# A change to a kernel

A Trainium2 kernel in Tile. Each change is traced through the code before it is run; then its result is given, and at the end why.

## The inputs

From the reference program:

~~~python
D_MODEL = 1024
BATCH = 1
SEQ = 512
DEPTH = 2
CHUNK = 64
Q_BLOCK = 128
N_HEADS = 4
HEAD_DIM = 128
BRANCH_W = N_HEADS * HEAD_DIM
RET_DK = HEAD_DIM
RET_DV = HEAD_DIM
GLA_DK = HEAD_DIM // 2
GLA_DV = HEAD_DIM
GLA_LOWRANK = 16
GLA_TAU = 16.0
FOX_D = HEAD_DIM
N_BRANCH = 3
D_FF = 2816
CONV_W = 3
ROPE_BASE = 10000.0
EPS = 1e-6
IN_SPLITS = (
    N_HEADS * RET_DK, N_HEADS * RET_DK, N_HEADS * RET_DV, N_HEADS * RET_DV,
    N_HEADS * GLA_DK, N_HEADS * GLA_DK, N_HEADS * GLA_DV, GLA_LOWRANK, N_HEADS * GLA_DV,
    N_HEADS * FOX_D, N_HEADS * FOX_D, N_HEADS * FOX_D, N_HEADS,
)
IN_W = sum(IN_SPLITS)
F32 = jnp.float32
N_MIXERS = 2
POOL_WINDOWS = (2, 4, 8, 16)
N_POOL_GROUPS = len(POOL_WINDOWS)
POOL_GROUP_DIM = D_MODEL // N_POOL_GROUPS
HEAD_DIM_2 = 64
N_HEADS_2 = D_MODEL // HEAD_DIM_2
D_ATTN = N_HEADS_2 * HEAD_DIM_2
ATTN_PATTERNS = ((128, 1), (512, 4), (2048, 16))
N_ATTN_GROUPS = len(ATTN_PATTERNS)
ROPE_THETA = 10000.0
NEG_INF = -1e30
def setup_inputs(seed=0):
    out = dict(first_inputs(seed))
    for name, value in second_inputs(seed + 1).items():
        if name != "x":
            out[name + "_2"] = value
    return out
def setup_inputs(seed=0):
    import zlib
    import numpy as np
    out = dict(_drawn_inputs(seed))
    spreads = {}
    factors = {'norm1_g': 4.917,
     'norm2_g': 5.738,
     'b_gla_a': 6.53,
     'b_fox_f': 6.911,
     'ret_norm_g': 8.0,
     'gla_norm_g': 8.0,
     'q_norm_g': 8.0,
     'k_norm_g': 8.0,
     'b_mg': 8.0,
     'b_conv': 8.0,
     'norm_mix_2': 8.0,
     'norm_ffn_2': 8.0,
     'pool_scale_2': 8.0,
     'attn_w_qkv_2': 3.392,
     'attn_w_out_2': 3.322}
    for name, (base, spread) in spreads.items():
        noise = np.random.default_rng([zlib.crc32(name.encode()), seed]).standard_normal(out[name].shape)
        drawn = base * np.exp(spread * noise) if base else spread * noise
        out[name] = jnp.asarray(drawn.astype(out[name].dtype))
    for name, factor in factors.items():
        out[name] = (out[name] * factor).astype(out[name].dtype)
    return out
~~~

## The kernel

This version passes the check below. Parts that the changes do not touch are left out, as marked.

~~~python
import math
from contextlib import ExitStack
import numpy as np
import concourse.bass as bass
import concourse.tile as tile
from concourse import mybir
from concourse.masks import make_identity
F32 = mybir.dt.float32
F32R = mybir.dt.float32r
AF = mybir.ActivationFunctionType
ALU = mybir.AluOpType
AX = mybir.AxisListType
# ... lines 13 to 18 left out
LA, LD = 2, 1
NG, NT = 31, 8
NADA = 16 + 4 * (8 + 12)
OFF_IN = dict(rq=0, rk=512, rv=1024, rg=1536, gq=2048, gk=2304, gv=2560, glr=3072, gg=3088, fq=3600, fk=4112, fv=4624, ff=5136)
_PL = dict(n1=8, n2=8, bada=48, retg=4, glag=1, qg=1, kg=1, bmg=24, bconv=22, wc0=22, wc1=22, wc2=22, bfox=1)
# ... lines 24 to 27 left out
        _PO[_k, _l] = _o
        _o += _n
for _k, _n in (("c", 8), ("nmix0", 8), ("nmix1", 8), ("nffn0", 8), ("nffn1", 8), ("nfin", 8), ("pscale", 8)):
    _PO[_k] = _o
# ... lines 32 to 38 stand in the diff
    f = np.float32
    i = np.arange(128)
    j = np.arange(512)
    cst = np.zeros((128, NCST), f)
    neg = f(-1e30)
    cst[:, 128:256] = np.where(i[None, :] >= i[:, None], f(0), neg)
    cst[:, 0:128] = cst[:, 256:384] = np.where(i[:, None] >= i[None, :], f(0), neg)
    cst[:, 384:512] = np.where((i[:, None] >= i[None, :]) & (i[:, None] % 4 == i[None, :] % 4), f(0), neg)
    cst[:, 512:640] = (i[:, None] > i[None, :]) & (i[:, None] // 64 == i[None, :] // 64)
    for n in range(2):
        cst[:, 640 + n] = i // 64 == n
    for r in range(4):
        cst[:, 642 + r] = i // 32 == r
        cst[:, 646 + r] = i % 4 == r
    cst[:, 650] = np.where((i // 32) % 2 == 0, 0.125, 0)
# ... lines 54 to 65 stand in the diff
        c, s = np.cos(ang).astype(f), np.sin(ang).astype(f)
        n = nrow // half
        C = np.concatenate([c] * n, 0)
        Sg = np.concatenate([s] * (n // 2) + [-s] * (n // 2), 0)
        return C, Sg
    C, Sg = rope_tab(64, 128)
    cr = np.concatenate([C, Sg], 1)
    half = 32
    inv = f(1.0) / (f(10000.0) ** (np.arange(0, 64, 2, dtype=f) / f(64)))
    ang = (np.arange(512, dtype=f)[None, :] * inv.astype(f)[:, None]).astype(f)
    c, s = np.cos(ang).astype(f), np.sin(ang).astype(f)
    C = np.concatenate([c] * 4, 0)
    Sg = np.concatenate([s, s, -s, -s], 0)
    perm = (4 * np.arange(128)[None, :] + np.arange(4)[:, None]).reshape(-1)
    cd2 = np.concatenate([C, Sg, C[:, perm], Sg[:, perm]], 1)
    cr2 = np.zeros((128, 8, 128), f)
# ... lines 82 to 84 left out
    for ib in range(4):
        for t in range(128):
            cr2[32 * ib + t // 4, 4 + ib, t] = 1
    return dict(cst=cst, cd=cd, cr=cr, cd2=cd2.astype(f), cr2=cr2.reshape(128, 1024))
def emit(tc, A, log, stop=None, dump=None):
    nc = tc.nc
    ctx = ExitStack()
    sb = ctx.enter_context(tc.tile_pool(name="sb", bufs=1))
# ... lines 93 to 95 left out
    def nm(p):
        uid[0] += 1
        return f"{p}_{uid[0]}"
    def g4(p, dt=F32, shape=(128, 1024)):
        return sb.tile(list(shape), dt, tag="g4", bufs=NG, name=nm(p))
    def t2(p, dt=F32):
        return sb.tile([128, 512], dt, tag="t2", bufs=NT, name=nm(p))
    def c16(p, dt=F32):
        return sb.tile([128, 16], dt, tag="c16", bufs=20, name=nm(p))
    def mmb():
        return pp.tile([128, 512], F32, tag="mm", bufs=5, name=nm("mm"))
    def sdb():
        return pp.tile([128, 512], F32, tag="sd", bufs=3, name=nm("sd"))
    V, ACT, PL, PE = nc.vector, nc.scalar, nc.gpsimd, nc.tensor
# ... lines 110 to 112 left out
    def dmp(name, ap):
        if dump is not None and name in dump:
            nc.sync.dma_start(dump[name], ap)
    par = sb.tile([128, NPAR], F32, name="par")
# ... lines 117 to 124 stand in the diff
    caus = cst[:, 0:128]
    ones = sb.tile([128, 2], F32, name="ones")
    mhalf = sb.tile([128, 16], F32, name="mhalf")
    nc.vector.memset(ones, 1.0)
    nc.vector.memset(mhalf, -0.5)
    one = ones[:, 0:1]
    def pc(key, l=None, i=0, n=1):
        o = _PO[key if l is None else (key, l)] + i
        return par[:, o:o + n]
# ... lines 134 to 140 stand in the diff
            t = g4("w")
            nc.sync.dma_start(t, wall[st["dma"]])
            stage[st["dma"]] = t
            st["dma"] += 1
    def w_hi(c):
        while st["hi"] <= min(c, NCH - 1):
            i = st["hi"]
            w_dma(i)
            his[i] = g4("wh", F32R)
            ACT.copy(his[i], stage[i])
            st["hi"] += 1
    def prep_to(c, eng=None):
# ... lines 153 to 159 stand in the diff
            st["prep"] += 1
    def take(spec):
        i = st["pos"]
        st["pos"] += 1
        log.append(spec)
        c, o = divmod(i, 8)
        prep_to(c + st["la"])
# ... lines 167 to 170 left out
    def tw(t, n=128):
        h, l, o = t
        return h[:, o:o + n], l[:, o:o + n]
    def cols(c0, n=128):
        return ((c0, n, 0),)
    def mm3(ps, t, x, start, stop):
        wh, wl = tw(t)
        xh, xl = x
        PE.matmul(ps, wh, xh, start=start, stop=False)
        PE.matmul(ps, wh, xl, start=False, stop=False)
        PE.matmul(ps, wl, xh, start=False, stop=stop)
# ... lines 182 to 188 left out
    def pump(n=2, ada=True):
        tick[0] += 1
        tick[1] = True
        k = 0
        while k < len(side) and n:
            try:
                r = next(side[k])
            except StopIteration:
                side.pop(k)
                continue
            k += 1
            if r is not False:
                n -= 1
        if ada and adaq:
            try:
                next(adaq[0])
            except StopIteration:
                adaq.pop(0)
        tick[1] = False
# ... lines 208 to 222 stand in the diff
        ps = [mmb() for _ in range(4)]
        kk = 8 // nt
        for k in range(8):
            ts = [take((name, idx, k * 128, c)) for c in cs]
            assert ts[0][0] is ts[-1][0]
            wh, wl = tw(ts[0], ncol)
            for tb in range(4):
                xh, xl = view(k, tb)
                PE.matmul(ps[tb][:, 0:ncol], xh, wh, start=k == 0, stop=False)
                PE.matmul(ps[tb][:, 0:ncol], xl, wh, start=False, stop=False)
# ... lines 233 to 238 left out
    def colsum(out, sq, c0, n):
        p = sdb()
        for i in range(n):
            PE.transpose(p[:, i * 128:(i + 1) * 128], sq[:, c0 + i * 128:c0 + (i + 1) * 128], ident)
        V.tensor_reduce(out, p[:, 0:n * 128].rearrange("p (a b) -> p a b", a=n), axis=AX.X, op=ALU.add)
# ... lines 244 to 246 left out
    def bcast(ps, r, n):
        for i in range(n):
            PE.transpose(ps[:, i * 128:(i + 1) * 128], r[:, i:i + 1].to_broadcast([128, 128]), ident)
# ... lines 250 to 284 left out
    def steps(g, n):
        for _ in range(n):
            next(g, None)
# ... lines 288 to 300 left out
    def upd_sq(upd):
        def f(m, ps):
            upd(m, ps, 0, 512)
            if m == 0:
                sqa["acc"] = sb.tile([128, 512], F32, tag="acc", bufs=1, name=nm("acc"))
# ... lines 306 to 309 left out
                PL.tensor_tensor(sqa["acc"], sqa["acc"], q, op=ALU.add)
        return f
    def boundary(name, idx, nk, k0, xs, upd, norm, cons):
        wt = {m: [take((name, idx, (k0 + k) * 128, cols(m * 128))) for k in range(nk)] for m in (6, 7)}
        pa = {6: mmb(), 7: mmb()}
        pb = {6: sdb(), 7: sdb()}
        sq = {}
        def half(m, ps, a, ka=0, kb=None):
            for k in range(ka, nk if kb is None else kb):
                xh, xl = xs[k]
                mm3(ps[m][:, 0:256], wt[m][k], (xh[:, a:a + 256], xl[:, a:a + 256]), k == 0, k == nk - 1)
        def fin(m, ps, a):
            upd(m, ps[m][:, 0:256], a, a + 256)
            sq[m, a] = t2("sqh")
            ACT.activation(sq[m, a][:, 0:256], x[m][:, a:a + 256], AF.Square)
        def tot(a):
            V.tensor_tensor(sqa["acc"][:, a:a + 256], sqa["acc"][:, a:a + 256], sq[6, a][:, 0:256], op=ALU.add)
            V.tensor_tensor(sqa["acc"][:, a:a + 256], sqa["acc"][:, a:a + 256], sq[7, a][:, 0:256], op=ALU.add)
        def sums(a):
            r = c16("rs")
# ... lines 330 to 353 stand in the diff
        fin(7, pb, 256)
        xdone()
# ... lines 356 to 361 stand in the diff
        def grp(k, a):
            for j in range(4):
# ... lines 364 to 370 stand in the diff
        for k in range(4, 7):
            grp(k, 0)
        bB = sdb()
# ... lines 374 to 379 stand in the diff
        for j in range(4):
            evacs[j](ps[j])
        pump()
    hview = lambda k, j, a: (h[k][:, 0, a:a + 256], h[k][:, 1, a:a + 256])
    modc = {}
    cact = sb.tile([128, 8], F32, name="cact")
    def ada_gen():
# ... lines 387 to 394 left out
        def fin(l, g, acc):
            mc = modc[l][:, 4 * g:4 * g + 4]
            colsum(mc, acc, 0, 4)
            V.tensor_tensor(mc, mc, pc("bada", l, 4 * g, 4), op=ALU.add)
            done.add((l, g))
        late = None
        for n, (l, g) in enumerate(seq):
            if l not in modc:
                modc[l] = sb.tile([128, 48], F32, tag="modc", bufs=2, name=nm("modc"))
            acc = sb.tile([128, 512], F32, tag="adaacc", bufs=2, name=nm("adaacc"))
            for cc in range(4):
# ... lines 406 to 409 left out
                for j in range(2):
                    kk = 2 * cc + j
# ... lines 412 to 428 left out
    def mod_norm(l, which, gkey):
        def f():
            need_mod(l, range(6 * which, 6 * which + 4))
            ab = c16("ab")
# ... lines 433 to 448 left out
    def rope_evac(dst, C, Sg):
        def f(m, ps):
            a, b = t2("ra"), t2("rb")
# ... lines 452 to 454 left out
            PL.tensor_tensor(dst, a, b, op=ALU.add)
        return f
    hx = lambda: xs_of(h)
    def attention1(l, group1):
        F = Flags()
        rgs = [g4("rgs", shape=(128, 2, 512)) for _ in range(2)]
# ... lines 461 to 479 stand in the diff
        tview = lambda k, tb: (h[k][:, 0, tb * 128:(tb + 1) * 128], h[k][:, 1, tb * 128:(tb + 1) * 128])
        W = ("w_in", (l,))
        hg = c16("hg")
        V.tensor_scalar(hg[:, 0:4], pc("retg", l, 0, 4), 0.5, None, op0=ALU.mult)
        V.tensor_scalar(hg[:, 4:5], pc("glag", l), 0.5, None, op0=ALU.mult)
        V.tensor_scalar(hg[:, 5:6], pc("qg", l), 128 ** -0.5, None, op0=ALU.mult)
        hb = sb.tile([128, 24], F32, tag="hb", bufs=1, name=nm("hb"))
        V.tensor_scalar(hb, pc("bmg", l, 0, 24), 0.5, None, op0=ALU.mult)
        w2b = sb.tile([17, 256], F32, tag="w2b", bufs=1, name=nm("w2b"))
        nc.sync.dma_start(w2b, A["w2b"][l])
# ... lines 490 to 492 left out
        rv = [g4("rv", shape=(128, 2, 512)) for _ in range(2)]
# ... lines 494 to 506 left out
        def blk3(b4, b2):
            return [b4[:, 0:512], b4[:, 512:896], b2[:, 0:256], b4[:, 896:1024]]
        def scores3():
            p0, p1, p2 = sdb(), sdb(), sdb()
            return [p0[:, 0:512], p1[:, 0:384], p2[:, 0:256], p1[:, 384:512]]
        def norm_out(key, hd, po, gcol, sil):
# ... lines 513 to 523 left out
            pt = sdb()
            for tb in range(4):
                PE.transpose(pt[:, tb * 128:(tb + 1) * 128], o[:, tb * 128:(tb + 1) * 128], ident)
            V.scalar_tensor_tensor(q, pt, gcol, sil, op0=ALU.mult, op1=ALU.mult)
            t = g4("br", F32R, (128, 2, 512))
            split(t, q, PL)
            outs[key, hd] = t
            F.add((key, hd))
            yield
        def ret_gen(hd):
# ... lines 534 to 552 stand in the diff
        gl = {}
        misc = sb.tile([128, 4, 36], F32, tag="misc", bufs=1, name=nm("misc"))
        V.memset(misc, 1.0)
        gk = g4("gk", shape=(128, 4, 256))
        gv = [g4("gv", shape=(128, 2, 512)) for _ in range(2)]
        gq = g4("gq", shape=(128, 2, 512))
        def decay_gen():
            ps = sdb()
            for tb in range(4):
                PE.transpose(ps[0:36, tb * 128:(tb + 1) * 128], misc[:, tb], ident)
# ... lines 563 to 574 left out
            la = g4("la")
            for i in range(2):
                ACT.activation(e[:, i * 512:(i + 1) * 512], p[i], AF.Abs)
                ACT.activation(e[:, i * 512:(i + 1) * 512], e[:, i * 512:(i + 1) * 512], AF.Exp, scale=-1.0)
            for i in range(2):
                V.tensor_scalar(la[:, i * 512:(i + 1) * 512], p[i], 0.0, None, op0=ALU.min)
            yield
            ACT.activation(e, e, AF.Ln, bias=1.0)
            ACT.activation(fp[0], fp[0], AF.Ln, bias=1.0)
# ... lines 584 to 589 stand in the diff
            for hd in range(4):
                nc.scalar.dma_start(gl["cB"][hd // 2][:, hd % 2], scr[hd:hd + 1].to_broadcast([128, 512]))
            F.add("cum")
# ... lines 593 to 609 stand in the diff
            gl["S"] = {}
            for pr in range(2):
                pk = [sdb(), sdb()]
                for n in range(8):
                    r0 = 64 * (n % 2)
                    for hh in range(2):
                        hd = 2 * pr + hh
                        PE.matmul(pk[n % 2][64 * hh:64 * hh + 64, (n // 2) * 128:(n // 2) * 128 + 128],
                                  gk[r0:r0 + 64, n // 2, hd * 64:hd * 64 + 64],
# ... lines 619 to 627 left out
        def gla_gen(hd):
# ... lines 629 to 632 left out
            po = sdb()
# ... lines 634 to 648 left out
        for hd in range(4):
# ... lines 650 to 662 left out
        def gate_y(n, m, bx):
            th = t2("gt")
            def gate_evac(_, ps):
                ACT.activation(th, ps, AF.Tanh, scale=0.5, bias=hb[:, n * 8 + m:n * 8 + m + 1])
            prodF("w_mg", (l,), 0, 8, hs, gate_evac, c0=cols(n * 1024 + 128 * m))
            def y_evac(_, ps):
                if n == 0:
                    V.scalar_tensor_tensor(mix[m], th, 1.0, ps, op0=ALU.add, op1=ALU.mult)
                else:
                    V.scalar_tensor_tensor(th, th, 1.0, ps, op0=ALU.add, op1=ALU.mult)
                    if n == 1:
                        PL.tensor_tensor(mix[m], mix[m], th, op=ALU.add)
                    else:
# ... lines 676 to 682 stand in the diff
        mark(f"ret{l}")
        bx = bx_of("ret")
        for hd in range(4):
            dmp(f"ret{l}{hd}", outs["ret", hd].bitcast(F32))
        for m in range(8):
            gate_y(0, m, bx)
        fqk = [g4("fqk", shape=(128, 2, 512)) for _ in range(4)]
        fv = [g4("fv", shape=(128, 2, 512)) for _ in range(2)]
# ... lines 691 to 700 left out
        def fn_gen(i, raw, ss):
# ... lines 702 to 708 left out
            for hd in range(4):
                p = sdb()
                for tb in range(4):
                    PE.transpose(p[:, tb * 128:(tb + 1) * 128], raw[tb // 2][:, tb % 2, hd * 128:(hd + 1) * 128], ident)
                ACT.activation(fqk[hd][:, i], p, AF.Copy, scale=gcol)
# ... lines 714 to 716 left out
        for i, key in enumerate(("fq", "fk")):
            raw = [g4("fraw", shape=(128, 2, 512)) for _ in range(2)]
            prodT(*W, OFF_IN[key], 512, tview, fn_evac(i, raw, c16("fss")))
# ... lines 720 to 725 stand in the diff
                             cB.rearrange("p (a b) -> p a b", a=4), op=ALU.subtract)
            yield
            q, k = fqk[hd][:, 0], fqk[hd][:, 1]
            p0, p1, p3 = sdb(), sdb(), sdb()
            sc = [p1[:, 256:384], p1[:, 0:256], p0[:, 0:384], p3[:, 0:512]]
            for ib in (3, 2, 1, 0):
                PE.matmul(sc[ib], q[:, ib * 128:(ib + 1) * 128], k[:, 0:(ib + 1) * 128], start=True, stop=True)
            e4, e2 = g4("fe4"), t2("fe2")
            E = [e4[:, 896:1024], e2[:, 0:256], e4[:, 512:896], e4[:, 0:512]]
            mx, sm = c16("fm"), c16("fs")
# ... lines 736 to 747 left out
            T = scores3()
# ... lines 749 to 751 left out
            a4, a2 = g4("fa4"), t2("fa2")
            A3 = blk3(a4, a2)
# ... lines 754 to 759 left out
            po = sdb()
# ... lines 761 to 770 left out
        for hd in range(4):
            side.append(fox_gen(hd))
        bx = bx_of("gla")
        for hd in range(4):
# ... lines 775 to 777 left out
        bx = bx_of("fox")
        for hd in range(4):
# ... lines 780 to 785 left out
        ps = [mmb() for _ in range(4)]
# ... lines 787 to 796 left out
    def ffn(first, up_spec, evac_a, evac_b, down, upd, nxt):
        us = upd_sq(upd)
        for part in range(2):
# ... lines 800 to 829 left out
            name, idx = down
# ... lines 831 to 849 left out
    def ffn2(i, first):
        def evac_g(f, ps):
            s = t2("g")
            ACT.activation(s, ps, AF.Silu)
            return s
        return ffn(first, lambda w, f, k: (("ffn_w_gate_2", "ffn_w_up_2")[w], (i,), k * 128, cols(f * 128)), evac_g, None,
# ... lines 856 to 861 stand in the diff
            for j in range(2):
                t = g4("ada", shape=(128, 4, 256))
# ... lines 864 to 950 stand in the diff
    def pool_mixer(first):
        U = {}
        order = (6, 7, 4, 5, 2, 3, 0, 1)
        pt = {}
        F = Flags()
        def u_evac(m, ps):
            buf = g4("pu", shape=(128, 528))
            PL.memset(buf[:, 0:16], 0.0)
            ACT.copy(buf[:, 16:528], ps)
            side.append(win_gen(m, buf))
# ... lines 961 to 985 left out
        def z_evac(m, ps):
            z[m] = g4("z", F32R, (128, 2, 512))
            sc = pc("pscale", None, m)
            ACT.activation(z[m][:, 0], ps, AF.Copy, scale=sc)
            V.scalar_tensor_tensor(z[m][:, 1], ps, sc, z[m][:, 0].bitcast(F32), op0=ALU.mult, op1=ALU.subtract)
        def z_group(g):
            drain(lambda: 2 * g in F and 2 * g + 1 in F)
            px = xs_of([pt[2 * g], pt[2 * g + 1]])
            for j in range(2):
                ps = sdb()
                for k in range(2):
                    mm3(ps, take(("pool_w_group_2", (0, g), k * 128, cols(j * 128))), px[k], k == 0, k == 1)
                z_evac(2 * g + j, ps)
        us = upd_sq(upd_plain)
        def w_out(ps, ks):
            for k in ks:
                for j in range(4):
                    mm3(ps[j], take(("pool_w_out_2", (0,), k * 128, cols(128 * j))), (z[k][:, 0], z[k][:, 1]), k == 6, k == 1)
                pump()
# ... lines 1005 to 1014 stand in the diff
        z_group(1)
        w_out(ps, (4, 5))
        z_group(0)
# ... lines 1018 to 1022 left out
        for m in (4, 5):
            prodF("pool_w_out_2", (0,), m, 8, zx, us)
        return lambda cons, norm: boundary("pool_w_out_2", (0,), 8, 0, zx, upd_plain, norm, cons)
    def attn_mixer(first):
# ... lines 1027 to 1037 left out
        def rot(ps, j, dst=None):
# ... lines 1039 to 1052 left out
        def k_evac(j):
            def f(ps):
                kt[j] = g4("k2", shape=(128, 512))
# ... lines 1056 to 1058 left out
        nmx = sb.tile([128, 16, 4], F32, tag="nmx", bufs=1, name="nmx")
        den = sb.tile([128, 16, 4], F32, tag="den", bufs=1, name="den")
        oT = [g4("oT", shape=(128, 2, 512)) for _ in range(4)]
        oT = [oT[j // 2][:, j % 2] for j in range(8)]
        def scores_exp(j, u):
# ... lines 1064 to 1070 stand in the diff
                    PE.matmul(ps[ib // 2][:, o + lo:o + 256], q[:, ib * 128:(ib + 1) * 128],
                              k[:, (ib - 1) * 128 + lo:(ib + 1) * 128], start=True, stop=True)
                e = g4("e2")
                V.tensor_tensor(e[:, 128:512], ps[0][:, 128:512], cst[:, 0:384], op=ALU.add)
                V.tensor_tensor(e[:, 512:1024].rearrange("p (a b) -> p a b", a=2), ps[1].rearrange("p (a b) -> p a b", a=2),
                                cst[:, 128:384].unsqueeze(1).to_broadcast([128, 2, 256]), op=ALU.add)
                V.tensor_reduce(nmx[:, hd, 0:1], e[:, 128:256], axis=AX.X, op=ALU.max, negate=True)
                V.tensor_reduce(nmx[:, hd, 1:4], e[:, 256:1024].rearrange("p (a b) -> p a b", a=3), axis=AX.X, op=ALU.max, negate=True)
                for ib in range(4):
# ... lines 1080 to 1093 left out
        def pair_gen(j):
# ... lines 1095 to 1097 left out
            if j >= 3:
                pair = g4("pt2", shape=(128, 2, 512))
            for us_ in ((0,), (1,)) if j < 3 else ((0, 1),):
                e = {u: scores_exp(j, u) for u in us_}
                for u in us_:
                    F.add(("s", 2 * j + u))
                yield
# ... lines 1105 to 1111 stand in the diff
                        V.tensor_copy(pt[u][:, 512:1024], T[1])
                    else:
                        pt[u] = pair[:, u]
                        T = sdb()
                        for r in range(4):
                            PE.transpose(T[:, r * 128:(r + 1) * 128], e[u][:, r * 128:(r + 1) * 128], ident)
                        (ACT.copy if u else V.tensor_copy)(pt[u], T)
# ... lines 1119 to 1121 left out
            po = sdb()
# ... lines 1123 to 1141 left out
        def alpha_gen():
# ... lines 1143 to 1156 left out
            lg = c16("lg")
# ... lines 1158 to 1213 left out
        v1 = [g4("v1", shape=(128, 2, 512)) for _ in range(2)]
        v2 = [g4("v2", shape=(128, 2, 512)) for _ in range(2)]
        v3 = g4("v3", shape=(128, 4, 256))
        tview = lambda k, tb: (h[k][:, 0, tb * 128:(tb + 1) * 128], h[k][:, 1, tb * 128:(tb + 1) * 128])
        tpview = lambda k, tb: (hp[k][0][:, tb], hp[k][1][:, tb])
        for which, j in seq[4:]:
            f = (q_evac if which == 0 else k_evac)(j)
# ... lines 1221 to 1227 stand in the diff
        F.add("v2")
        prodT(*W, 2816, 256, tpview, lambda tb, ps: ACT.copy(v3[:, tb], ps))
        F.add("v3")
        drain(lambda: "alpha" in F)
        ot, pts, scaled = {}, {}, {}
        def scale_o(j):
            drain(lambda: ("o", j) in F)
            t = t2("os")
# ... lines 1236 to 1254 left out
        ps = [mmb() for _ in range(4)]
# ... lines 1256 to 1261 left out
        for j in range(8):
# ... lines 1263 to 1267 left out
            pump(2)
        for i in range(4):
            us(i, ps[i])
        ox = [ot[k] for k in range(8)]
        for m in (4, 5):
            prodF("attn_w_out_2", (0,), m, 8, ox, us)
        return lambda cons, norm: boundary("attn_w_out_2", (0,), 8, 0, ox, upd_plain, norm, cons)
# ... lines 1275 to 1295 stand in the diff
        def after(norm):
            b = bnd
            return lambda cons: b(cons, norm)
        bnd = attention1(0, start_group)
        bnd = ffn1(0, after(mod_norm(0, 1, "n2")))
        bnd = attention1(1, after(mod_norm(1, 0, "n1")))
        bnd = ffn1(1, after(mod_norm(1, 1, "n2")))
        bnd = pool_mixer(after(plain_norm("nmix0")))
        bnd = ffn2(0, after(plain_norm("nffn0")))
        bnd = attn_mixer(after(plain_norm("nmix1")))
        bnd = ffn2(1, after(plain_norm("nffn1")))
# ... lines 1307 to 1317 left out
    for i, (name, idx, r0, ranges) in enumerate(log):
        w = inputs[name][idx]
        c, o = divmod(i, 8)
        for c0, n, dst in ranges:
# ... lines 1322 to 1328 left out
        for half in range(2):
# ... lines 1330 to 1362 left out
    put("pscale", I["pool_scale_2"][0])
    return par
def _build(stop=None, dump_shapes=None):
# ... lines 1366 to 1372 stand in the diff
    if dump_shapes is not None:
        dump = {k: nc.dram_tensor("dbg_" + k, s, F32, kind="ExternalOutput").ap() for k, s in dump_shapes.items()}
    log = []
    with tile.TileContext(nc) as tc:
        n = emit(tc, A, log, stop, dump)
    if stop is None:
# ... lines 1379 to 1394 left out
~~~

## The check

Each version is built for the chip and then run in the instruction-level simulator with its race detector on. The run must end, and the outputs must be finite and agree with the reference within bounds. A version can fail by a data race, a semaphore race, a deadlock, NaN or inf, wrong values, a read of memory that it has not written, or a refusal by the build. The simulator fills memory that was never written with NaN and refuses most reads of bytes that still belong to an earlier tile. Tile gives a tile its slot at its first write; tiles of one tag take their slots in the order in which the code first writes them, while other ready work may be reordered; a deadlock over slots is found when the kernel is built.

## Change 1, to the kernel above

~~~diff
--- before.py
+++ after.py
@@ -32,7 +32,7 @@
     _o += _n
 NPAR = _o
 _CO = dict(caus=0, prev=128, caus_=256, g2m=384, umat=512, cind=640, selm=642, selr=646, ma=650, mb=651, inv=652)
-NCST = 652 + 64
+NCST = 652 + 64 + 4
 class _Stop(Exception):
     pass
 def _shape_constants():
@@ -54,12 +54,14 @@
     cst[:, 651] = np.where((i // 32) % 2 == 1, 0.125, 0)
     for g, w in enumerate((2, 4, 8, 16)):
         cst[:, 652 + 16 * g:668 + 16 * g] = (f(w) / np.minimum(np.arange(16) + 1, w).astype(f))[None]
-    cd = np.zeros((128, 4, 512))
+    lg = [math.log1p(-2.0 ** (-5.0 - h)) for h in range(4)]
+    cd = np.zeros((128, 2, 4, 128))
     for h in range(4):
-        lg = math.log1p(-2.0 ** (-5.0 - h))
-        ok = (j[None, :] // 64) >= (i[:, None] // 64)
-        cd[:, h] = np.where(ok, np.exp(np.abs(j[None, :] - i[:, None]) * lg), 0) * 128 ** -0.5
-    cd = cd.reshape(128, 2048).astype(f)
+        ok = (i[None, :] // 64) >= (i[:, None] // 64)
+        cd[:, 0, h] = np.where(ok, np.exp(np.abs(i[None, :] - i[:, None]) * lg[h]), 0) * 128 ** -0.5
+        cd[:, 1, h] = np.exp(i * lg[h])[None]
+        cst[:, 716 + h] = np.exp((128 - i) * lg[h]) * 128 ** -0.5
+    cd = cd.reshape(128, 1024).astype(f)
     def rope_tab(half, nrow):
         inv = f(10000.0) ** (-np.arange(half, dtype=f) / f(half))
         ang = (np.arange(512, dtype=f)[None, :] * inv.astype(f)[:, None]).astype(f)
@@ -117,8 +119,6 @@
     cst = sb.tile([128, NCST], F32, name="cst")
     nc.sync.dma_start(par, A["par"])
     x = [sb.tile([128, 512], F32, name=f"x{k}") for k in range(8)]
-    for k in range(8):
-        nc.sync.dma_start(x[k], A["xT"][k * 128:(k + 1) * 128])
     ident = sb.tile([128, 128], F32, name="ident")
     make_identity(nc, ident)
     umat = cst[:, 512:640]
@@ -134,7 +134,7 @@
     wall = A["wall"]
     st = dict(dma=0, prep=0, pos=0)
     stage, prepped = {}, {}
-    st.update(hi=0, la=LA)
+    st.update(hi=0, la=LA, ha=1)
     his = {}
     def w_dma(c):
         while st["dma"] <= min(c, NCH - 1):
@@ -153,7 +153,7 @@
         while st["prep"] <= min(c, NCH - 1):
             i = st["prep"]
             w_dma(i + 1 + LD)
-            w_hi(i + 1)
+            w_hi(i + st["ha"])
             l = g4("wl", F32R)
             (eng or V).tensor_tensor(l, stage.pop(i), his[i].bitcast(F32), op=ALU.subtract)
             prepped[i] = (his.pop(i), l)
@@ -208,15 +208,14 @@
     def drain(flagfn):
         while not flagfn():
             pump(2, ada=False)
-    def prodF(name, idx, m, nk, xs, evac, k0=0, c0=None, rows=None, do_pump=True):
+    def prodF(name, idx, m, nk, xs, evac, k0=0, c0=None, ada=True):
         ps = mmb()
         tiles = []
         for k in range(nk):
             t = take((name, idx, (k0 + k) * 128, cols(m * 128) if c0 is None else c0))
             mm3(ps, t, xs[k], k == 0, k == nk - 1)
         evac(m, ps)
-        if do_pump:
-            pump()
+        pump(2, ada)
     def prodT(name, idx, c0, ncol, view, evac):
         cs = [cols(c0 + i) for i in range(0, ncol, 128)] if isinstance(c0, int) else c0
         nt = len(cs)
@@ -330,24 +329,29 @@
             colsum(r[:, 0:2], sqa["acc"], a, 2)
             rstd_of(r[:, 0:2], 2, D)
             return r
+        if norm is not None:
+            Ac, Bc = norm()
         half(6, pa, 0)
         fin(6, pa, 0)
         half(7, pa, 0)
         fin(7, pa, 0)
         tot(0)
         c0 = st["pos"] // 8
+        cut = (5 * nk + 7) // 8
+        half(6, pb, 256, 0, cut)
+        ra = sums(0)
         prep_to(c0 + 2)
-        half(6, pb, 256)
+        half(6, pb, 256, cut)
         fin(6, pb, 256)
-        ra = sums(0)
-        prep_to(c0 + 3)
-        half(7, pb, 256, 0, nk // 2)
+        cut = nk // 4
+        half(7, pb, 256, 0, cut)
         bA = sdb()
         bcast(bA, ra, 2)
-        half(7, pb, 256, nk // 2)
         if norm is None:
-            return bA, fin, tot, sums, pb
-        Ac, Bc = norm()
+            cons(bA)
+            half(7, pb, 256, cut)
+            return fin, tot, sums, pb
+        half(7, pb, 256, cut)
         new_h()
         ng = norm_gen(0, 256, bA, Ac, Bc)
         steps(ng, 3)
@@ -356,6 +360,8 @@
         steps(ng, 2)
         tot(256)
         steps(ng, 4)
+        prep_to(c0 + 3)
+        st["la"] = 1
         specs, evacs, view = cons
         ps = [mmb() for _ in range(4)]
         ct = {}
@@ -364,7 +370,15 @@
                 if a == 0:
                     ct[k, j] = take(specs(k, j))
                 xh, xl = view(k, j, a)
-                mm3(ps[j][:, a:a + 256], ct[k, j], (xh, xl), k == 0, k == 7)
+                if k:
+                    mm3(ps[j][:, a:a + 256], ct[k, j], (xh, xl), False, k == 7)
+                else:
+                    wh, wl = tw(ct[k, j])
+                    PE.matmul(ps[j][:, a:a + 256], wh, xh, start=True, stop=False)
+                    PE.matmul(ps[j][:, a:a + 256], wl, xh, start=False, stop=False)
+            if k == 0:
+                for j in range(4):
+                    PE.matmul(ps[j][:, a:a + 256], tw(ct[0, j])[0], view(0, j, a)[1], start=False, stop=False)
         for k in range(4):
             grp(k, 0)
         rb = sums(256)
@@ -374,6 +388,7 @@
         bcast(bB, rb, 2)
         ng = norm_gen(256, 512, bB, Ac, Bc)
         steps(ng, 9)
+        st["la"] = LA
         grp(7, 0)
         for k in range(8):
             grp(k, 256)
@@ -461,19 +476,17 @@
         rg = [rgs[i // 2][:, i % 2] for i in range(4)]
         qk = [g4("rqk", shape=(128, 2, 512)) for _ in range(4)]
         cR = g4("cR", shape=(128, 2, 512))
-        cD2 = [g4("cD", shape=(128, 2, 512)) for _ in range(2)]
+        cD = g4("cD", shape=(128, 2, 4, 128))
         def tables():
             nc.sync.dma_start(cR, A["cr"].rearrange("p (a b) -> p a b", a=2))
-            for i in range(2):
-                nc.sync.dma_start(cD2[i], A["cd"][:, i * 1024:(i + 1) * 1024].rearrange("p (a b) -> p a b", a=2))
+            nc.sync.dma_start(cD, A["cd"].rearrange("p (a b c) -> p a b c", a=2, b=4))
         if l == 0:
             st["late"] = tables
         else:
             tables()
-        cD = [cD2[i // 2][:, i % 2] for i in range(4)]
         ropes = {(i, j): rope_evac(qk[j][:, i], cR[:, 0], cR[:, 1]) for i in range(2) for j in range(4)}
         gcols = [cols(OFF_IN["rg"] + 128 * j) for j in range(4)] + [cols(OFF_IN["rq"] + 128 * j) for j in range(4)]
-        nfirst = 6 if l == 0 else 4
+        nfirst = 7 if l == 0 else 4
         group1((lambda k, j: ("w_in", (l,), k * 128, gcols[j]),
                 [silu2_evac(rg[j]) for j in range(4)] + [(lambda f: lambda ps: f(0, ps))(ropes[0, j]) for j in range(nfirst - 4)], hview))
         hs = hx()
@@ -534,19 +547,34 @@
             if hd == 1:
                 yield
             q, k = qk[hd][:, 0], qk[hd][:, 1]
-            sc = scores3()
-            a4, a2 = g4("ra4"), t2("ra2")
-            A3 = blk3(a4, a2)
-            for jb in range(4):
-                PE.matmul(sc[jb], k[:, jb * 128:(jb + 1) * 128], q[:, jb * 128:512], start=True, stop=True)
-            for jb in range(4):
-                V.tensor_tensor(A3[jb], sc[jb], cD[hd][:, 0:512 - 128 * jb], op=ALU.mult)
+            sc, sk = sdb(), sdb()
+            ak = g4("rak", shape=(128, 2, 512))
+            v4 = lambda t: t.rearrange("p (a b) -> p a b", a=4)
+            bl = lambda t, b: t[:, b * 128:(b + 1) * 128]
+            at, kw = ak[:, 0], ak[:, 1]
+            for b in range(4):
+                PE.matmul(bl(sc, b), bl(k, b), bl(q, b), start=True, stop=True)
+            for b in range(3):
+                PE.transpose(bl(sk, b), bl(k, b), ident)
+            V.tensor_tensor(v4(at), v4(sc), cD[:, 0, hd].unsqueeze(1).to_broadcast([128, 4, 128]), op=ALU.mult)
+            ACT.activation(kw[:, 0:384], sk[:, 0:384], AF.Copy, scale=cst[:, 716 + hd:717 + hd])
+            PL.tensor_tensor(v4(q), v4(q), cD[:, 1, hd].unsqueeze(1).to_broadcast([128, 4, 128]), op=ALU.mult)
+            yield
+            rvb = lambda b: rv[b // 2][:, b % 2, hd * 128:(hd + 1) * 128]
+            pk = sdb()
+            for b in range(3):
+                PE.matmul(bl(pk, b), bl(kw, b), rvb(b), start=True, stop=True)
+            R = t2("rR")
+            g = math.exp(128 * math.log1p(-2.0 ** (-5.0 - hd)))
+            ACT.copy(R[:, 0:128], pk[:, 0:128])
+            for b in (1, 2):
+                V.scalar_tensor_tensor(bl(R, b), bl(R, b - 1), g, bl(pk, b), op0=ALU.mult, op1=ALU.add)
             yield
             po = sdb()
-            for ib in range(4):
-                for jb in range(ib + 1):
-                    PE.matmul(po[:, ib * 128:(ib + 1) * 128], A3[jb][:, (ib - jb) * 128:(ib - jb + 1) * 128],
-                              rv[jb // 2][:, jb % 2, hd * 128:(hd + 1) * 128], start=jb == 0, stop=jb == ib)
+            for b in range(4):
+                PE.matmul(bl(po, b), bl(at, b), rvb(b), start=True, stop=b == 0)
+                if b:
+                    PE.matmul(bl(po, b), bl(q, b), bl(R, b - 1), start=False, stop=True)
             yield from norm_out("ret", hd, po, hg[:, hd:hd + 1], rg[hd])
         for hd in range(4):
             side.append(ret_gen(hd))
@@ -584,6 +612,7 @@
             PL.tensor_tensor(la, la, e, op=ALU.subtract)
             V.tensor_tensor_scan(fp[2], fp[1], fp[0], 0.0, op0=ALU.add, op1=ALU.subtract)
             yield
+            yield
             gl["cB"] = [g4("cB", shape=(128, 2, 512)) for _ in range(2)]
             scr = dr.tile([4, 512], F32, name=nm("scr"))
             nc.scalar.dma_start(scr, fp[2])
@@ -593,17 +622,18 @@
             p = [sdb(), sdb()]
             for tb in range(4):
                 PE.matmul(p[tb // 2][:, tb % 2 * 256:tb % 2 * 256 + 256], umat, la[:, tb * 256:(tb + 1) * 256], start=True, stop=True)
+            for i in range(2):
+                ACT.activation(e[:, i * 512:(i + 1) * 512], p[i], AF.Exp, scale=1.0 / 16)
+            gkf = gk.rearrange("p a b -> p (a b)")
+            PL.tensor_tensor(gkf, gkf, e, op=ALU.mult)
+            yield
             pa = sdb()
             for pr in range(2):
                 for tb in range(4):
                     PE.matmul(pa[:, pr * 8 + tb * 2:pr * 8 + tb * 2 + 2], la[:, tb * 256 + pr * 128:tb * 256 + pr * 128 + 128],
                               cst[:, 640:642], start=True, stop=True)
-            for i in range(2):
-                ACT.activation(e[:, i * 512:(i + 1) * 512], p[i], AF.Exp, scale=1.0 / 16)
             gl["a"] = c16("ga")
             ACT.activation(gl["a"], pa[:, 0:16], AF.Exp, scale=1.0 / 16)
-            gkf = gk.rearrange("p a b -> p (a b)")
-            PL.tensor_tensor(gkf, gkf, e, op=ALU.mult)
             yield
             while not F.old("gv"):
                 yield False
@@ -676,7 +706,7 @@
                         V.tensor_tensor(th, mix[m], th, op=ALU.add)
                         mixed[m] = g4("mx", F32R, (128, 2, 512))
                         split(mixed[m], th)
-            prodF("w_br", (l, n), m, 4, bx, y_evac)
+            prodF("w_br", (l, n), m, 4, bx, y_evac, ada=n == 0)
         def bx_of(key):
             drain(lambda: all((key, hd) in F for hd in range(4)))
             return xs_of([outs[key, hd] for hd in range(4)])
@@ -720,6 +750,8 @@
         def fox_gen(hd):
             while not F.old(("fn", 0), ("fn", 1), "cum", "fv"):
                 yield False
+            if hd == 1:
+                yield
             cB = gl["cB"][hd // 2][:, hd % 2]
             nD = t2("nD")
             PL.tensor_tensor(nD.rearrange("p (a b) -> p a b", a=4), caus.unsqueeze(1).to_broadcast([128, 4, 128]),
@@ -856,6 +888,9 @@
                    ("ffn_w_down_2", (i,)), upd_plain, None)
     def start_group(cons):
         ACT.activation(cact, pc("c", None, 0, 8), AF.Silu)
+        specs, evacs, view = cons
+        nj = len(evacs)
+        st["la"] = st["ha"] = 0
         at = {}
         def ada_dma(k):
             at[k] = []
@@ -864,87 +899,119 @@
                 nc.sync.dma_start(t, A["wada"][2 * k + j].rearrange("p (a b) -> p a b", a=4))
                 at[k].append(t)
         ada_dma(0)
-        w_dma(0)
+        for k in range(8):
+            nc.sync.dma_start(x[k], A["xT"][k * 128:(k + 1) * 128])
         ada_dma(1)
         w_dma(1)
         ada_dma(2)
+        w_dma(2)
+        ada_dma(3)
+        ada_dma(4)
         AB = c16("AB")
-        ac = {}
-        def ada_ops(k, nd):
-            w = lambda kk: at[k][kk // 4][:, kk % 4]
-            b = [t[:, o:o + 256] for t in (g4("ab"), g4("ab")) for o in range(0, 1024, 256)]
-            a = b[-1]
-            ac[k] = a
-            for i in range(8 - nd):
-                ACT.activation(b[i], w(nd + i), AF.Copy, scale=cact[:, nd + i:nd + i + 1])
-            for i in range(1, 8 - nd):
-                PL.tensor_tensor(b[0], b[0], b[i], op=ALU.add)
-            yield
-            V.tensor_scalar(a, w(0), cact[:, 0:1], None, op0=ALU.mult)
-            for kk in range(1, nd):
-                V.scalar_tensor_tensor(a, w(kk), cact[:, kk:kk + 1], a, op0=ALU.mult, op1=ALU.add)
-                yield
-            yield
-            V.tensor_tensor(a, a, b[0], op=ALU.add)
-            yield
-        def ada_cols(k, g):
-            ab = AB[:, 2 * k:2 * k + 2]
-            steps(g, 2)
-            colsum(ab, ac.pop(k), 0, 2)
-            steps(g, 1)
-            V.tensor_tensor(ab, ab, bpair[:, 2 * k:2 * k + 2], op=ALU.add)
-            V.tensor_scalar(ab[:, 1:2], ab[:, 1:2], 1.0, pc("n1", 0, k), op0=ALU.add, op1=ALU.mult)
         bpair = c16("bp")
         V.tensor_copy(bpair.rearrange("p (k j) -> p j k", j=2), pc("bada", 0, 0, 16).rearrange("p (j k) -> p j k", j=2))
-        acc = sb.tile([128, 512], F32, tag="acc", bufs=1, name=nm("acc"))
+        ac = {}
+        def ada_mul(k, nd):
+            b2 = [t[:, o:o + 512] for t in (g4("ab"), g4("ab")) for o in (0, 512)]
+            b = [t[:, o:o + 256] for t in b2 for o in (0, 256)]
+            for i in range(8 - nd):
+                ACT.activation(b[i], at[k][(nd + i) // 4][:, (nd + i) % 4], AF.Copy, scale=cact[:, nd + i:nd + i + 1])
+            for i in range(1, (8 - nd) // 2):
+                PL.tensor_tensor(b2[0], b2[0], b2[i], op=ALU.add)
+            PL.tensor_tensor(b[0], b[0], b[1], op=ALU.add)
+            if nd % 2:
+                PL.tensor_tensor(b[0], b[0], b[7 - nd], op=ALU.add)
+            ac[k] = (b[-1], b[0], nd)
+        def ada_sum(k):
+            a, b0, nd = ac[k]
+            V.tensor_scalar(a, at[k][0][:, 0], cact[:, 0:1], None, op0=ALU.mult)
+            yield
+            for kk in range(1, nd):
+                V.scalar_tensor_tensor(a, at[k][kk // 4][:, kk % 4], cact[:, kk:kk + 1], a, op0=ALU.mult, op1=ALU.add)
+                yield
+            V.tensor_tensor(a, a, b0, op=ALU.add)
+            yield
+        def ada_cols(k, fill=iter(())):
+            ab = AB[:, 2 * k:2 * k + 2]
+            p = sdb()
+            a = ac.pop(k)[0]
+            for i in range(2):
+                PE.transpose(p[:, i * 128:(i + 1) * 128], a[:, i * 128:(i + 1) * 128], ident)
+            V.tensor_reduce(ab, p[:, 0:256].rearrange("p (a b) -> p a b", a=2), axis=AX.X, op=ALU.add)
+            steps(fill, 1)
+            V.tensor_tensor(ab, ab, bpair[:, 2 * k:2 * k + 2], op=ALU.add)
+            steps(fill, 1)
+            V.tensor_scalar(ab[:, 1:2], ab[:, 1:2], 1.0, pc("n1", 0, k), op0=ALU.add, op1=ALU.mult)
+            steps(fill, 1)
+        Ac, Bc = (lambda k: AB[:, 2 * k + 1:2 * k + 2]), (lambda k: AB[:, 2 * k:2 * k + 1])
+        def ada_pe(p, k, kks):
+            for kk in kks:
+                PE.matmul(p[0:1, 0:256], cact[:, kk:kk + 1], at[k][kk // 4][:, kk % 4], start=kk == 0, stop=kk == 7)
+        def ada_ab(p, k):
+            row = sb.tile([1, 256], F32, tag="row", bufs=1, name=nm("row"))
+            ACT.copy(row, p[0:1, 0:256])
+            p2 = sdb()
+            for i in range(2):
+                PE.matmul(p2[:, i:i + 1], row[:, i * 128:(i + 1) * 128], one[0:1], start=True, stop=True)
+            ab = AB[:, 2 * k:2 * k + 2]
+            V.tensor_tensor(ab, p2[:, 0:2], bpair[:, 2 * k:2 * k + 2], op=ALU.add)
+            V.tensor_scalar(ab[:, 1:2], ab[:, 1:2], 1.0, pc("n1", 0, k), op0=ALU.add, op1=ALU.mult)
+        p0 = sdb()
+        ada_pe(p0, 0, range(8))
+        acc = [sb.tile([128, 512], F32, tag="acc", bufs=1, name=nm("acc")), t2("acc2")]
         for k in range(8):
-            if k == 0:
-                ACT.activation(acc, x[k], AF.Square)
+            a, e = (acc[1], PL) if k < 4 else (acc[0], V)
+            if k % 4 == 0:
+                ACT.activation(a, x[k], AF.Square)
             else:
                 q = t2("sq")
                 ACT.activation(q, x[k], AF.Square)
-                V.tensor_tensor(acc, acc, q, op=ALU.add)
+                e.tensor_tensor(a, a, q, op=ALU.add)
+        V.tensor_tensor(acc[0], acc[0], acc[1], op=ALU.add)
         r = c16("rs")
-        colsum(r[:, 0:4], acc, 0, 4)
+        colsum(r[:, 0:4], acc[0], 0, 4)
         rstd_of(r[:, 0:4], 4, D)
-        steps(ada_ops(0, 6), 9)
-        pB = sdb()
-        bcast(pB, r, 4)
-        g1 = ada_ops(1, 3)
-        steps(g1, 1)
-        ada_cols(0, iter(()))
+        ada_ab(p0, 0)
+        p1 = sdb()
+        ada_pe(p1, 1, range(3))
+        prep_to(0)
+        pb = sdb()
+        bcast(pb, r, 4)
         new_h()
-        specs, evacs, view = cons
-        nj = len(evacs)
-        ps = [mmb() for _ in range(5)] + [sdb()]
-        Ac, Bc = (lambda k: AB[:, 2 * k + 1:2 * k + 2]), (lambda k: AB[:, 2 * k:2 * k + 1])
-        st["la"] = 0
-        def norm_s(k):
+        def norm_s(k, fill, pB):
             t = norm_t(k, 0, 512, pB, Ac)
             norm_h(k, 0, 512, t, Bc)
-            prep_to((k * nj + nj - 1) // 8, PL if k % 3 == 2 else V)
+            steps(fill, 9)
             norm_l(k, 0, 512, t, Bc)
-        norm_s(0)
-        steps(g1, 3)
+        norm_s(0, iter(()), pb)
+        pB = t2("rB")
+        ACT.copy(pB, pb)
+        ada_pe(p1, 1, range(3, 8))
+        ada_ab(p1, 1)
+        ps = [mmb() for _ in range(5)] + [sdb() for _ in range(nj - 5)]
+        prep_to(1)
         for k in range(8):
-            if k + 3 < 8:
-                ada_dma(k + 3)
-            elif k == 5:
+            if 4 < k + 4 < 8:
+                ada_dma(k + 4)
+            if k == 4:
                 nc.sync.dma_start(cst, A["cst"])
                 st.pop("late", lambda: None)()
-            gn = ada_ops(k + 2, 3) if k < 6 else iter(())
-            steps(gn, 1)
+            sn = iter(())
+            if k < 6:
+                ada_mul(k + 2, 4)
+                sn = ada_sum(k + 2)
             ts = [take(specs(k, j)) for j in range(nj)]
             for j in range(nj):
-                if j == 2 and k < 7:
-                    steps(g1, 9)
-                    g1 = gn
-                    ada_cols(k + 1, g1)
-                    norm_s(k + 1)
+                if j == (k == 0) and k < 7:
+                    if k:
+                        ada_cols(k + 1, sn)
+                    norm_s(k + 1, sn, pB)
+                    if k < 6:
+                        prep_to(((k + 2) * nj + nj - 1) // 8, PL)
                 mm3(ps[j], ts[j], (h[k][:, 0], h[k][:, 1]), k == 0, k == 7)
             if k >= 5:
                 prep_to((k + 1) * nj // 8 + k - 5)
-        st["la"] = LA
+        st["la"], st["ha"] = LA, 1
         for j in range(nj):
             evacs[j](ps[j])
         adaq.append(ada_gen())
@@ -1005,10 +1072,10 @@
         u = lambda m: prodF("pool_w_in_2", (0,), m, 8, hs, u_evac)
         u(2)
         u(3)
+        u(0)
+        u(1)
         z_group(3)
-        u(0)
         z_group(2)
-        u(1)
         pump()
         ps = [mmb() for _ in range(4)]
         w_out(ps, (6, 7))
@@ -1064,7 +1131,7 @@
             hd = 2 * j + u
             q, k = qt[j][:, u], kt[j]
             if j < 3:
-                ps = [sdb(), sdb()]
+                ps = [sdb(), mmb()]
                 for ib in range(4):
                     o = (ib % 2) * 256
                     lo = 128 if ib == 0 else 0
@@ -1105,7 +1172,7 @@
                 for u in us_:
                     if j < 3:
                         pt[u] = g4("pt")
-                        T = [sdb(), sdb()]
+                        T = [sdb(), mmb()]
                         for o in range(1, 8):
                             PE.transpose(T[o // 4][:, o % 4 * 128:o % 4 * 128 + 128], e[u][:, o * 128:(o + 1) * 128], ident)
                         ACT.copy(pt[u][:, 128:512], T[0][:, 128:512])
@@ -1221,7 +1288,6 @@
             prodF(*W, 0, 8, hs if j < 3 else hp, lambda m, ps: f(ps), c0=qkcols(which, j))
             if (which, j) == (0, 2):
                 F.add("go")
-            if (which, j) == (1, 2):
                 prodT(*W, [cols(2048 + 128 * i) for i in range(3)] + [()], 384, tview, lambda tb, ps: ACT.copy(v1[tb // 2][:, tb % 2, 0:384], ps))
                 F.add("v1")
         prodT(*W, [cols(2432 + 128 * i) for i in range(3)] + [()], 384, tpview, lambda tb, ps: ACT.copy(v2[tb // 2][:, tb % 2, 0:384], ps))
@@ -1275,21 +1341,40 @@
     def plain_norm(key):
         return lambda: ((lambda k: pc(key, None, k)), None)
     def finish(bnd):
-        bA, fin, tot, sums, pb = bnd(None, None)
         g = pc("nfin", None, 0, 8)
-        def outp(k, a, b):
-            t = t2("out")
-            V.scalar_tensor_tensor(t[:, 0:256], x[k][:, a:a + 256], g[:, k:k + 1], b[:, 0:256], op0=ALU.mult, op1=ALU.mult)
-            nc.sync.dma_start(A["out"][k * 128:(k + 1) * 128, a:a + 256], t[:, 0:256])
+        view = A["out"].rearrange("(k p) t -> p k t", p=128)
+        oA = [g4("out", shape=(128, 4, 256)) for _ in range(2)]
+        oB = [t2("out").rearrange("p (k t) -> p k t", k=2) for _ in range(4)]
+        bAs = []
+        def out_a(k):
+            V.scalar_tensor_tensor(oA[k // 4][:, k % 4], x[k][:, 0:256], g[:, k:k + 1], bAs[0][:, 0:256], op0=ALU.mult, op1=ALU.mult)
+            if k % 4 == 3:
+                nc.sync.dma_start(view[:, k - 3:k + 1, 0:256], oA[k // 4])
+        def early(bA):
+            bAs.append(bA)
+            for k in range(4):
+                out_a(k)
+            for k in range(7):
+                ACT.activation(x[k][:, 256:512], x[k][:, 256:512], AF.Copy, scale=g[:, k:k + 1])
+        fin, tot, sums, pb = bnd(early, None)
         fin(7, pb, 256)
         tot(256)
+        out_a(4)
         rb = sums(256)
-        for k in range(8):
-            outp(k, 0, bA)
+        for k in range(5, 8):
+            out_a(k)
+        ACT.activation(x[7][:, 256:512], x[7][:, 256:512], AF.Copy, scale=g[:, 7:8])
         bB = sdb()
         bcast(bB, rb, 2)
-        for k in range(8):
-            outp(k, 256, bB)
+        rB = t2("rB")
+        ACT.copy(rB[:, 0:256], bB[:, 0:256])
+        for k in (0, 1):
+            PL.tensor_tensor(oB[0][:, k], x[k][:, 256:512], rB[:, 0:256], op=ALU.mult)
+        for k in range(2, 8):
+            V.tensor_tensor(oB[k // 2][:, k % 2], x[k][:, 256:512], bB[:, 0:256], op=ALU.mult)
+            if k % 2:
+                (nc.sync if k % 4 == 1 else nc.scalar).dma_start(view[:, k - 1:k + 1, 256:512], oB[k // 2])
+        nc.scalar.dma_start(view[:, 0:2, 256:512], oB[0])
     def layers():
         bnd = None
         sqa["names"] = ["a0", "f0", "a1", "f1", "p", "g0", "at", "g1"]
@@ -1366,7 +1451,7 @@
     import concourse.bacc as bacc
     nc = bacc.Bacc("TRN2", target_bir_lowering=False, num_devices=1)
     shapes = dict(wall=(NCH, 128, 1024), wada=(NADA, 128, 1024), par=(128, NPAR), xT=(D, S), w2b=(2, 17, 256),
-                  cst=(128, NCST), cd=(128, 2048), cr=(128, 1024), cd2=(128, 2048), cr2=(128, 1024))
+                  cst=(128, NCST), cd=(128, 1024), cr=(128, 1024), cd2=(128, 2048), cr2=(128, 1024))
     A = {k: nc.dram_tensor("in_" + k, s, F32, kind="ExternalInput").ap() for k, s in shapes.items()}
     A["out"] = nc.dram_tensor("out_0", (D, S), F32, kind="ExternalOutput").ap()
     dump = None
~~~

### Trace

1. Hunks in order.
- `NCST` becomes 720; `cst[:, 716+h]` is added; `cd` becomes (128, 2, 4, 128).
- The `x` loads move into `start_group`.
- `st["ha"]` is new; `prodF` loses `rows`/`do_pump` and gains `ada`.
- `boundary`: `norm()` moves up, the cuts and `prep_to` move, and the `k == 0` matmuls of `grp` are reordered.
- `attention1` gets one `cD` tile and `nfirst` 7; `ret_gen` becomes a blockwise recurrence.
- `decay_gen` and `fox_gen` get changed yields.
- `start_group` is rewritten (tags `g4`, `t2`, `sd`, `row`).
- `pool_mixer` changes its order; the attention scores take one `mm` bank; `v1` moves earlier.
- `finish` is rewritten; the `cd` DRAM shape changes.

2. Retention algebra. Is the block form equal to the full decay? For i = 128b+i' and j = 128b'+j' with b' < b, i−j = i' + (128−j') + 128(b−b'−1). `q` is multiplied by `cD[:, 1, hd]` = exp(i'·lg) along time. `kw` is the transposed k, scaled per partition by exp((128−j')·lg)·128^−0.5. `R` multiplies by g = exp(128·lg) per further block: R0 = pk0, R1 = R0·g + pk1, R2 = R1·g + pk2. Block 3 uses R2, so block 0 gets g², which is b−b'−1 = 2. The diagonal uses `cD[:, 0, hd]` with the 64-chunk mask, and cross blocks were always unmasked. The result equals the old table.

3. Orientation in `ret_gen`. `bl(sc, b)` is k_bᵀ·q_b, with rows j and columns i. As lhsT with v_b it gives rows i. `bl(pk, b)` = kw_bᵀ·v_b has rows d, matching q_b as lhsT. `kw` is written in columns 0:384 and read for b = 0..2; `R` is read in blocks 0..2, all written. The in-place `q` multiply follows the score matmuls in code, and Tile orders the write after that read. The later matmul correctly reads scaled q. Pool's operands are all SBUF. The Trainium skill says GpSimd cannot touch PSUM; only V and ACT read `sc`, `sk`, `pk`.

4. PSUM flags in `po`. For each b above 0, the start matmul is followed immediately by the second one, before the next block's start. A later start clears bits of the bank but not data (the Trainium skill, PSUM page), and earlier blocks are complete. Closed.

5. `sd` slots in `ret_gen`: sc and sk are consumed in the same step, then pk alone, then po. The old code took three at once. `rv` is still first read one yield after the scores, so the readiness condition is no weaker. The `cst` column is loaded at k = 4 in `start_group`, before the generators are appended.

6. `cD`: the DMA view (a=2, b=4, c=128) matches the tile and the 1024-wide DRAM tensor. `cD[:, 0, hd]` is [128,128], broadcast to [128,4,128]. Fits.

7. `boundary`. `half(6, pb, 256, 0, cut)` for nk = 8 has cut 5, then 5..7; start only at k 0, stop only at 7. For half 7 the cut is 2. `sd` holds pb6, colsum, then pb7, bA; pb6 is read out by `fin(6)` before bA. At most three are live. `norm()` now runs before any of these banks is written, so ada transposes inside it find free slots.
In `grp(0, a)` four separate banks open with wh·xh and wl·xh, then wh·xl with stop False; k = 7 stops. `grp(7, 0)` ends the left half before `grp(0, 256)` clears that bank's bits. No partial sum is lost.

8. Weights with `ha` = 0. Does `his[i]` exist? `w_hi(i + 0)` makes i before the subtraction. `la` = 0 makes `take` prepare c itself. At k = 0 positions 0..6 lie in chunk 0; at k = 3, 21..27 in chunks 2,3; at k = 7, 49..55 in chunk 6. Each exists.

9. Ada in `start_group`. `at[0..4]` are loaded first, 5..7 at k = 1..3. `ada_mul(k+2, 4)` writes b[0..3]; b2[0] += b2[1] folds b2,b3 into b0,b1, then b0 += b1. b[7] is the separate sum. `ada_sum` has 1+3+1 = 5 yields, and `steps(fill, 9)` in `norm_s` finishes it an iteration before `ada_cols` pops it. For k = 1: `ada_cols(2)` uses the sum finished in `norm_s(1, sn)` at k = 0. For k = 6: `ada_cols(7)` uses the sum made at k = 5.
The PE path for 0 and 1 forms cactᵀ·W in p[0:1, 0:256], and `row` times `one[0:1]` turns it into two columns. K = 1 at partition 0 on both sides is legal. The sums match the old column sums.

10. `sd` there: p0, colsum, p2, then p1 and pb with p2 as third. `pb` is copied to `rB`, so when `ps[5]` and `ps[6]` (nj = 7) take two banks, `ada_cols` rotates through the third. `mm` gives five. Could that deadlock? `ps[5]`/`ps[6]` are written at k = 0, after pb's and p2's last readers in code. It does not.

11. The g4 load at start is 10 ada tiles and a few weight tiles; later ab, weights and cR/cD come while ada tiles end. About 25 against 31 as far as printed. `x` is DMAed before its first Square. `acc[1]` is written at k = 0, added by Pool for 1..3; `acc[0]` starts at k = 4.

12. Attention: `ps = [sdb(), mmb()]` and T likewise. With four `mm` held in `prodT`, the fifth rotates; each is read by V in the same step that writes it. T[0] columns 0:128 are unwritten, and the copy reads 128:512. `v1` needs only `h`, available from the start of the mixer. Pool order: `u(0)`, `u(1)` write `pu` before the z tiles; takes log themselves, so the packed weights follow.

13. `decay_gen`: `e` multiplies `gk` in the step that formerly did so, with no new wait missing; `pa` is taken after p is read out. The extra yields move the later steps to a later pump.

14. `finish`. Scaling `x[k][:, 256:512]` in place for k = 0..6: does anyone still need the raw half? Squares are already in acc, and x[6]'s Square came in `fin(6, pb, 256)`. x[7] is scaled after `fin(7)`. oB[0] by Pool from `rB`, oB[1..3] by V, k = 3,5,7 trigger stores, and the final store covers oB[0]. oA stores cover 0..3 and 4..7. ACT and V both read bB; Tile serializes the two engines' accesses to the one bank of this tile. bA lives with pb7 and colsum, three banks, and is done before bB needs more than a freed slot.

15. Callers in left-out lines could still pass `do_pump` or `rows`; none is printed. SBUF growth is `row` (1 KiB) and 16 bytes of `cst`.

16. No fault follows from the printed lines. The riskiest access is the in-place `q` scaling between two matmul uses, closed by code order and Tile's tracking. The forecast is that the version passes.

Verdict before the run: it passes the check (chance of passing: 80 in 100).

### Result

The version passed the check.

## Why change 1 passed

A near version read memory that it had not written, or went out of bounds:

~~~text
RuntimeError: Attempt to read data for sbuf tensor AB_22_129 (id: 41) accessed memory that's uninitialized
~~~

From that version to this one (the hunks that bear on the fault; 9 others are left out):

~~~diff
--- before.py
+++ after.py
@@ -968,4 +988,5 @@
         ACT.copy(pB, pb)
         ada_pe(p1, 1, range(3, 8))
+        ada_ab(p1, 1)
         ps = [mmb() for _ in range(5)] + [sdb() for _ in range(nj - 5)]
         prep_to(1)
~~~

`AB` is the tile that the near version's message names. `norm_s(k)` reads `AB[:, 2 * k + 1:2 * k + 2]` and `AB[:, 2 * k:2 * k + 1]`, so every pair of columns needs a writer earlier in the code.

Pair 0 comes from `ada_ab(p0, 0)`, before `norm_s(0, iter(()), pb)`. Pairs 2 to 7 come from `ada_cols(k + 1, sn)` at k = 1 to 6. At k = 0 that call is skipped by `if k:`, while `norm_s(1, sn, pB)` still runs, so only `ada_ab(p1, 1)` writes columns 2 and 3. It stands after `ada_pe(p1, 1, range(3, 8))` closes the eight-matmul sum and before the k loop.

The near version finished that sum in `p1` but lacked `ada_ab(p1, 1)`. Its message names `AB_22_129` as uninitialized. It gives no instruction pair; the likely reader is `norm_t` or `norm_h` for k = 1, whose bodies are left out. The missing line alone explains the message; no run differing only in that line is shown.

The deciding rule is in the stated check and the message: most reads of bytes never written are refused, this one of `AB` among them. Tile orders a reader behind a recorded writer, but with none there is nothing to order. The pass covers the simulator only.

On a chip. No chip run of this version is shown, and a pass in the simulator leaves that open.

The trace in hindsight. The forecast was right. Step 9 decided it: it covers pairs 0 and 1 by the matmul path and pairs 2 to 7 by `ada_cols`, with each sum finished an iteration earlier. It does not quote `ada_ab(p1, 1)` or place it before `norm_s(1, sn, pB)`, which is the line that the near version lacked. The count in step 11, "About 25 against 31", is an estimate resting partly on left-out lines, and step 15 rests on callers that are not printed. The result shows for this build that the slots sufficed and that no call was refused, which also answers the slot question of step 10; it does not confirm the count itself.

To carry over. When a change splits the writing of one tile's columns between a special path for the first indices and a loop, list the writer of every column pair and check that each stands before its first reader, above all at the index where the loop's guard skips its write.
